# A change to a kernel

A Trainium2 kernel in raw Bass. Each change is traced through the code before it is run; then its result is given, and at the end why.

## The inputs

From the reference program:

~~~python
D_MODEL = 1024
BATCH = 1
SEQ = 256
DEPTH = 2
EPS = 1e-6
ROPE_THETA = 10000.0
MIX_WIDTH = 1024
RET_HEADS = 4
RET_HEAD_DIM = 128
RET_WIDTH = RET_HEADS * RET_HEAD_DIM
RET_CHUNK = 128
HGRN_HEADS = 4
HGRN_DK = 128
HGRN_DV = 128
HGRN_WIDTH = HGRN_HEADS * HGRN_DK
HGRN_CHUNK = 64
AB_IN = 4 * RET_WIDTH + 4 * HGRN_WIDTH
SB_HEADS = 4
SB_HEAD_DIM = 128
SB_WIDTH = SB_HEADS * SB_HEAD_DIM
DIFF_HEADS = 4
DIFF_QK_DIM = 64
DIFF_V_DIM = 128
DIFF_WIDTH = DIFF_HEADS * DIFF_V_DIM
CD_IN = 3 * SB_WIDTH + 3 * DIFF_WIDTH
Q_BLOCK = 128
N_GROUPS = 4
EXPERTS_PER_GROUP = 8
N_EXPERTS = N_GROUPS * EXPERTS_PER_GROUP
TOP_K = 2
EXPERT_FF = 512
ROW_BLOCK = 256
kernel_name = "hybrid_ret_hgrn2_stickbreak_diffattn_hiermoe"
F32 = jnp.float32
~~~

The reference program's inputs, by name, type and shape:

~~~text
x: float32 [1, 256, 1024]
positions: int32 [1, 256]
norm_mix: float32 [2, 1024]
norm_ffn: float32 [2, 1024]
w_in_ab: float32 [1, 1024, 4096]
w_out_ab: float32 [1, 1024, 1024]
ret_gnorm: float32 [1, 4, 128]
hgrn_lb_logits: float32 [3, 512]
hgrn_onorm: float32 [1, 4, 128]
w_in_cd: float32 [1, 1024, 3072]
w_out_cd: float32 [1, 1024, 1024]
diff_qnorm: float32 [1, 64]
diff_knorm: float32 [1, 64]
diff_lam_q1: float32 [1, 64]
diff_lam_k1: float32 [1, 64]
diff_lam_q2: float32 [1, 64]
diff_lam_k2: float32 [1, 64]
diff_subln: float32 [1, 128]
router_group_w: float32 [2, 1024, 4]
router_group_b: float32 [2, 4]
router_expert_w: float32 [2, 1024, 32]
router_expert_b: float32 [2, 32]
w_gate: float32 [2, 32, 1024, 512]
w_up: float32 [2, 32, 1024, 512]
w_down: float32 [2, 32, 512, 1024]
~~~

## The kernel

This version passes the check below. Parts that the changes do not touch are left out, as marked.

~~~python
from contextlib import ExitStack
import math
import numpy as np
import concourse.bass as bass
from concourse import mybir
ALU = mybir.AluOpType
ACT = mybir.ActivationFunctionType
F32 = mybir.dt.float32
I32 = mybir.dt.int32
AX = mybir.AxisListType.X
P = 128
SEQ = 256
D = 1024
LOG_EXP = "natural_log_exp_and_others"
TC = SEQ // P
KC = D // P
HEADS = 4
HD = 128
GROUP_W = HEADS * HD
EPS = 1e-6
SUB = 16
NSUB = SEQ // SUB
N_GROUPS = 4
PER_GROUP = 8
N_EXPERTS = N_GROUPS * PER_GROUP
FF = 512
FC = FF // P
SLOTS = 64
PAIRS = N_EXPERTS // 2
OVER_ROUNDS = SEQ // SLOTS - 1
FIRST_CONSTS = P + 96
N_SMALL = 20
RING = 6
UNIT = 4096
UNITS_IN = (8, 6)
UNITS_OUT = 2
UNITS_PAIR = 6
BIG = 1e30
LAM_INIT = 0.8 - 0.6 * math.exp(-0.3 * 1)
TWO_PI_HI = 6.28125
TWO_PI_LO = 2 * math.pi - 6.28125
ROUND = 1.5 * 2.0 ** 23
F_FLOOR = math.exp(-10.0)
K_FLOOR = 1e-18
SCALE = HD ** -0.5
SCALE_DIFF = 64 ** -0.5
TRI = 384
BLOCKS = ((5, 4, 0, 1, 2, 6, 3, 7), (0, 1, 3, 4, 5, 2))
TURNED = ((5, 4), (0, 1))
ROOTS = ((2, 2), (20, 8), (28, 8), (2, 2), (2, 2), (44, 16), (44, 16), (44, 8), (2, 2))
def shape_constants():
    p = np.arange(P)[:, None]
# ... lines 53 to 73 left out
    for name, a in parts.items():
        where[name] = (at, at + a.shape[1])
        at += a.shape[1]
    return np.ascontiguousarray(np.concatenate([a.astype(np.float32) for a in parts.values()], 1)), where
class InTurn:
    def __init__(self, eng, sem, base=0):
        self.eng, self.sem, self.base, self.n = eng, sem, base, 0
    def __call__(self, instruction):
        self.n += 1
        instruction.then_inc(self.sem, 1)
        self.eng.wait_ge(self.sem, self.base + self.n)
def build(nc, t, where, const_width, stop_after=4):
    with ExitStack() as ctx:
        def sb(name, shape, dt=F32):
            return ctx.enter_context(nc.sbuf_tensor(name, shape, dt))
        def sem(name):
            return ctx.enter_context(nc.semaphore(name))
        ring = sb("ring", [P, RING, UNIT])
        consts = sb("consts", [P, const_width])
        x = sb("x", [P, TC, D])
        h = sb("h", [P, TC, KC, P])
        hT = sb("hT", [P, KC, SEQ])
        mixed = sb("mixed", [P, TC, D])
        gain = sb("gain", [P, D])
        small = sb("small", [P, 96])
        pos_i = sb("pos_i", [P, TC], I32)
        rope = sb("rope", [P, 2, TC, 96])
        psum = ctx.enter_context(nc.psum_tensor("psum", [P, 8, 512], F32))
        def const(name):
            return consts[:, where[name][0]:where[name][1]]
        ident, before, from_on = const("ident"), const("before"), const("from_on")
        ones = const("ones")
        sin_t, cos_t = rope[:, 0], rope[:, 1]
        arena_w = 12416
        arena = sb("arena", [P, arena_w])
        taken = {}
        def part(who, width, shape=None, **dims):
            a = taken.get(who, 0)
            taken[who] = a + width
            assert taken[who] <= arena_w, (who, taken)
            v = arena[:, a:a + width]
            return v.rearrange(shape, **dims) if shape else v
        qT = part("mix", 1024, "p (h t) -> p h t", h=HEADS)
        kT = part("mix", 1024, "p (h t) -> p h t", h=HEADS)
        q2T = part("mix", 1024, "p (h t) -> p h t", h=HEADS)
        k2T = part("mix", 1024, "p (h t) -> p h t", h=HEADS)
        val = part("mix", 1024, "p (c n) -> p c n", c=TC)
        val2 = part("mix", 1024, "p (c n) -> p c n", c=TC)
        st = part("mix", 2 * TRI, "p (b n) -> p b n", b=2)
        keep_mix = taken["mix"]
        cumf = part("mix", 1024, "p (h t) -> p h t", h=HEADS)
        tmp = part("mix", 1024)
        st2 = part("mix", HEADS * TRI, "p (h n) -> p h n", h=HEADS)
        ke0 = h[:, :, :, :].rearrange("p a b s -> p (a b) s")
        ke1 = part("mix", NSUB // 2 * P, "p (i s) -> p i s", s=P)
        taken["mix1"] = keep_mix
        h_flat = h[:, :, :, :].rearrange("p a b s -> p (a b s)")
        sta = h_flat[:, 0:HEADS * TRI].rearrange("p (h n) -> p h n", h=HEADS)
        sbe = h_flat[:, HEADS * TRI:(HEADS + 1) * TRI]
        sbz = part("mix1", 2 * TRI, "p (b n) -> p b n", b=2)
        sbl = part("mix1", TRI)
        dss = part("mix1", 4 * TRI, "p (b c n) -> p b c n", b=2, c=2)
        dff = part("mix1", 2 * TRI, "p (b n) -> p b n", b=2)
        tmp1 = part("mix1", 1024)
        tmp2 = part("mix1", 1024)
        xT = part("moe", KC * P, "p (c s) -> p c s", c=KC)
        sel = part("moe", TC * P, "p (c s) -> p c s", c=TC)
        selw = part("moe", TC * P, "p (c s) -> p c s", c=TC)
        spread = part("moe", TC * P, "p (c t) -> p c t", c=TC)
        sig = part("moe", FF)
        act_h = part("moe", FF, "p (c s) -> p c s", c=FC)
        actT = part("moe", FC * P, "p (c s) -> p c s", c=FC)
        y_sb = part("moe", D)
        rt = part("moe", 2048)
        rank = part("moe", TC * (N_EXPERTS + 2), "p (c e) -> p c e", c=TC)
        wtab = part("moe", TC * (N_EXPERTS + 2), "p (c e) -> p c e", c=TC)
        picked = part("moe", TC * N_EXPERTS, "p (c e) -> p c e", c=TC)
        rw = sb("rw", [P, 2, KC, 36])
        rb = sb("rb", [P, 2, 36])
        gcol = sb("gcol", [P, 2, KC])
        lbt = sb("lbt", [P, 3, HEADS])
        lbw = sb("lbw", [P, 4, HEADS])
        retg = sb("retg", [P, 2, GROUP_W])
        dg = sb("dg", [P, 2, 64])
        dlam = sb("dlam", [P, 4, 64])
        subln = sb("subln", [P, HD])
        over_i = sb("over_i", [P, 2], I32)
        names = ["small_landed", "x_landed", "first_landed", "pos_landed", "lb_landed", "gain_landed", "gain_used", "unit_used", "stored",
                 "act_turn", "dve_turn", "rope_args", "rope_ready", "zeroed", "pos_ready",
                 "squares", "normed", "h_turned", "hT_ready", "lb_in", "lb_exp",
                 "f_sig", "keys_log", "f_ready", "f_log", "cum_ready", "q_sig", "mid_in", "mid_exp", "qe_ready",
                 "ke_ready", "scores_done", "st_ready", "pv_done", "sq_out", "out_used",
                 "roped", "turned", "turned_sb", "val_ready", "gate_sig", "gated", "mix_turned", "mixT_ready",
                 "out_first", "added", "finished", "finished_first",
                 "stick_abs", "stick_log", "stick_l", "stick_r", "stick_arg", "stick_a",
                 "diff_in", "diff_max", "diff_exp", "diff_a", "diff_turned", "diff_aT", "lam_dot", "lam_exp",
                 "logits_done", "group_max", "group_exp", "top_diff", "top_exp", "picked_ready", "ranks_done",
                 "route_ready", "norm_sq", "root_in", "root_out", "router_ready"]
        S = {n: sem(n) for n in names}
        proj_used = [sem(f"proj_used{i}") for i in range(2)]
        landed = [sem(f"landed{i}") for i in range(RING)]
        over_landed = {(l, i): sem(f"over{l}_landed{i}") for l in range(2) for i in range(RING)}
        MOE_NAMES = ["sel_ready", "gathered", "xT_ready", "sig_ready", "act_ready",
                     "turned", "actT_ready", "y_ready", "spread_done", "round_done", "added",
                     "turn", "used"]
        M = {l: {n: sem(f"moe{l}_{n}") for n in MOE_NAMES} for l in range(2)}
        block = ctx.enter_context(nc.Block())
        def unit_base(layer):
            return layer * (UNITS_IN[0] + UNITS_OUT + UNITS_PAIR * PAIRS)
        def moe_base(layer):
            return unit_base(layer) + UNITS_IN[layer] + UNITS_OUT
        def wait_unit(eng, u):
            eng.wait_ge(landed[u % RING], 16 * (u // RING + 1))
        def and_wait(eng, instruction, signal, value):
            instruction.then_inc(signal, 1)
            eng.wait_ge(signal, value)
        def proj(g):
            return psum[:, 2 * (g % 2):2 * (g % 2) + 2, :]
        def wait_projected(eng, n):
            eng.wait_ge(S["unit_used"], n if n <= UNITS_IN[0] else unit_base(1) + n - UNITS_IN[0])
        def flat(a):
            return a.rearrange("p a b -> p (a b)")
        def heads(a):
            return a.rearrange("p c (h d) -> p c h d", h=HEADS)
        @block.sync
        def _(sp):
            w_in = (t["w_in_ab"], t["w_in_cd"])
            w_out = (t["w_out_ab"], t["w_out_cd"])
            def load_unit(u, dst_cols, src):
                if u >= RING:
                    sp.wait_ge(S["unit_used"], u - RING + 1)
                sp.dma_start(dst_cols(ring[:, u % RING, :]), src).then_inc(landed[u % RING], 16)
            def pair_units(layer, pair):
                for w, rows in (("w_gate", KC), ("w_up", KC), ("w_down", FC)):
                    for e in range(2):
                        yield t[w][layer, bass.ds(2 * pair + e, 1)].rearrange("a (p c) n -> p (a c n)", c=rows)
            sp.dma_start(x[:, :, :], t["x"].rearrange("b (c p) d -> p (b c) d", p=P)).then_inc(S["x_landed"], 16)
            sp.dma_start(consts[:, 0:FIRST_CONSTS], t["consts"][:, 0:FIRST_CONSTS]).then_inc(S["first_landed"], 16)
            sp.dma_start(gain[:, :], t["norm_mix"][0:1, :].broadcast_to([P, D])).then_inc(S["gain_landed"], 16)
            def load_in(layer, n):
                b = BLOCKS[layer][n]
                src = w_in[layer][0].rearrange("(p c) n -> p c n", c=KC)[:, :, b * 512:(b + 1) * 512]
                load_unit(unit_base(layer) + n, lambda s: s.rearrange("p (c n) -> p c n", c=KC), src)
            load_in(0, 0)
            with nc.allow_non_contiguous_dma("small tables"):
                sp.dma_start(pos_i[:, :], t["positions"].rearrange("b (c p) -> p (b c)", p=P)).then_inc(S["pos_landed"], 16)
                sp.dma_start(lbt[:, :, :], t["hgrn_lb_logits"].rearrange("r (h p) -> p r h", p=P)).then_inc(S["lb_landed"], 16)
# ... lines 221 to 233 left out
                for l in range(2):
                    small_loads.append((gcol[:, l, :], t["norm_ffn"][l].rearrange("(c p) -> p c", p=P)))
                    small_loads.append((rw[:, l, :, 0:4], t["router_group_w"][l].rearrange("(c p) n -> p c n", p=P)))
                    small_loads.append((rw[:, l, :, 4:36], t["router_expert_w"][l].rearrange("(c p) n -> p c n", p=P)))
                    small_loads.append((rb[:, l, 0:4], t["router_group_b"][l:l + 1, :].broadcast_to([P, 4])))
                    small_loads.append((rb[:, l, 4:36], t["router_expert_b"][l:l + 1, :].broadcast_to([P, 32])))
                for dst, src in small_loads:
                    sp.dma_start(dst, src).then_inc(S["small_landed"], 16)
            assert len(small_loads) == N_SMALL
            for layer in range(2):
                base = unit_base(layer)
                for n in range(2 if layer == 0 else 0, UNITS_IN[layer]):
                    load_in(layer, n)
                sp.wait_ge(S["gain_used"], 2 * layer + 1)
                sp.dma_start(gain[:, :], t["norm_ffn"][layer:layer + 1, :].broadcast_to([P, D])).then_inc(S["gain_landed"], 16)
                for n in range(UNITS_OUT):
                    src = w_out[layer][0, 512 * n:512 * (n + 1), :].rearrange("(c p) n -> p c n", p=P)
                    load_unit(base + UNITS_IN[layer] + n, lambda s: s.rearrange("p (c n) -> p c n", c=4), src)
                mb = moe_base(layer)
                with sp.Fori(0, PAIRS) as i:
                    for j, src in enumerate(pair_units(layer, i)):
                        sp.wait_ge(S["unit_used"], i * UNITS_PAIR + (mb + 2 * (j // 2) + 2 - RING))
                        sp.dma_start(ring[:, (mb + j) % RING, :], src).then_inc(landed[(mb + j) % RING], 16)
                sp.wait_ge(S["route_ready"], layer + 1)
                count = sp.value_load(over_i[0:1, layer:layer + 1], min_val=0, max_val=SEQ)
                with sp.If(count > SLOTS):
                    sp.wait_ge(S["unit_used"], mb + UNITS_PAIR * PAIRS)
                    m = M[layer]
                    for j, src in enumerate(pair_units(layer, 0)):
                        sp.dma_start(ring[:, j, :], src).then_inc(over_landed[layer, j], 16)
                    def over_pair(n, pair):
                        for j, src in enumerate(pair_units(layer, pair)):
                            sp.wait_ge(m["used"], (n - 1) * UNITS_PAIR + (2 * (j // 2) + 2))
                            sp.dma_start(ring[:, j, :], src).then_inc(over_landed[layer, j], 16)
                    with sp.Fori(1, PAIRS) as i:
                        over_pair(i, i)
                    with sp.Fori(1, OVER_ROUNDS) as r:
                        with sp.Fori(0, PAIRS) as i:
                            over_pair(r * PAIRS + i, i)
                    sp.wait_ge(m["used"], OVER_ROUNDS * PAIRS * UNITS_PAIR)
                with sp.Else():
                    sp.nop()
                if layer == 0:
# ... lines 277 to 281 left out
        ACC, GATE, UP, YB = 0, 4, 5, 6
        def wait_pair(eng, layer, rnd, i, units):
            if isinstance(rnd, int):
                eng.wait_ge(S["unit_used"], i * UNITS_PAIR + (moe_base(layer) + units))
            else:
                eng.wait_ge(M[layer]["used"], (rnd - 1) * (PAIRS * UNITS_PAIR) + i * UNITS_PAIR + units)
        def moe_pe(pe, layer, over, rnd):
            m = M[layer]
            n17, n16 = rnd * (PAIRS + 1), rnd * PAIRS
            mb = moe_base(layer)
            def gather():
                for c in range(KC):
                    for tc in range(TC):
                        mm = pe.matmul(psum[:, YB + c // 4, (c % 4) * P:(c % 4 + 1) * P], h[:, tc, c, :],
                                       sel[:, tc, :], start=tc == 0, stop=tc == TC - 1)
                mm.then_inc(m["gathered"], 1)
            def spread_back():
                for tc in range(TC):
                    for n in range(2):
                        mm = pe.matmul(psum[:, ACC + 2 * tc + n, :], spread[:, tc, :],
                                       y_sb[:, 512 * n:512 * (n + 1)], start=False, stop=False,
                                       skip_group_check=True)
                mm.then_inc(m["spread_done"], 1)
            def unit(i, j):
                if over:
                    pe.wait_ge(over_landed[layer, j], ((rnd - 1) * PAIRS + i + 1) * 16)
                    return ring[:, j, :]
                u = mb + j
                pe.wait_ge(landed[u % RING], i * 16 + 16 * (u // RING + 1))
                return ring[:, u % RING, :]
            used = m["used"] if over else S["unit_used"]
            pe.wait_ge(m["y_ready"], 2 * (n17 + 1))
            for b in range(4):
                pe.matmul(psum[:, ACC + b, :], spread[:, 0, :], y_sb[:, 0:512], start=True, stop=False,
                          skip_group_check=True)
            pe.wait_ge(m["sel_ready"], n17 + 1)
            pe.wait_ge(S["normed"], TC * (2 * layer + 2))
            gather()
            with pe.Fori(0, PAIRS) as i:
                pe.wait_ge(m["xT_ready"], n17 + i + 1)
                for bank, w in ((GATE, 0), (UP, 2)):
                    wa = unit(i, w).rearrange("p (c n) -> p c n", c=KC)
                    wb = unit(i, w + 1).rearrange("p (c n) -> p c n", c=KC)
                    for c in range(KC):
                        pe.matmul(psum[0:SLOTS, bank, :], xT[:, c, 0:SLOTS], wa[:, c, :],
                                       start=c == 0, stop=c == KC - 1)
                        mm = pe.matmul(psum[SLOTS:P, bank, :], xT[:, c, SLOTS:P], wb[:, c, :],
                                       start=c == 0, stop=c == KC - 1)
                    mm.then_inc(used, 2)
                pe.wait_ge(m["y_ready"], 2 * (n17 + i + 1))
                spread_back()
                pe.wait_ge(m["sel_ready"], n17 + i + 2)
                gather()
                pe.wait_ge(m["act_ready"], n16 + i + 1)
                for c in range(FC):
                    pe.transpose(psum[:, GATE, c * P:(c + 1) * P], act_h[:, c, :], ident)
                for tc in range(TC):
                    mm = pe.transpose(psum[:, UP, tc * P:(tc + 1) * P], selw[:, tc, :], ident)
                mm.then_inc(m["turned"], 1)
                pe.wait_ge(m["actT_ready"], n16 + i + 1)
                pe.wait_ge(m["xT_ready"], n17 + i + 2)
                wa = unit(i, 4).rearrange("p (c n) -> p c n", c=FC)
                wb = unit(i, 5).rearrange("p (c n) -> p c n", c=FC)
                for n in range(2):
                    for c in range(FC):
                        pe.matmul(psum[0:SLOTS, YB + n, :], actT[:, c, 0:SLOTS],
                                       wa[:, c, 512 * n:512 * (n + 1)], start=c == 0, stop=c == FC - 1)
                        mm = pe.matmul(psum[SLOTS:P, YB + n, :], actT[:, c, SLOTS:P],
                                       wb[:, c, 512 * n:512 * (n + 1)], start=c == 0, stop=c == FC - 1)
                mm.then_inc(used, 2)
            pe.wait_ge(m["y_ready"], 2 * (n17 + PAIRS + 1))
            spread_back()
        def moe_act(act, layer, over, rnd):
            m = M[layer]
            n17, n16 = rnd * (PAIRS + 1), rnd * PAIRS
            def keep_gathered():
                nc.scalar.copy(xT, psum[:, YB:YB + 2, :].rearrange("p b (c s) -> p (b c) s", s=P)).then_inc(m["xT_ready"], 1)
            act.wait_ge(m["gathered"], n17 + 1)
            keep_gathered()
            with act.Fori(0, PAIRS) as i:
                wait_pair(act, layer, rnd, i, 2)
                nc.scalar.activation(sig, psum[:, GATE, :], ACT.Sigmoid).then_inc(m["sig_ready"], 1)
                act.wait_ge(m["gathered"], n17 + i + 2)
                keep_gathered()
                act.wait_ge(m["turned"], n16 + i + 1)
                nc.scalar.copy(actT, psum[:, GATE, :].rearrange("p (c s) -> p c s", c=FC))
                nc.scalar.copy(spread, psum[:, UP, 0:TC * P].rearrange("p (c s) -> p c s", c=TC)).then_inc(m["actT_ready"], 1)
                wait_pair(act, layer, rnd, i, 6)
                nc.scalar.copy(y_sb[:, 0:512], psum[:, YB, :]).then_inc(m["y_ready"], 1)
        def clear_outputs(layer):
            nc.vector.memset(y_sb, 0.0).then_inc(M[layer]["y_ready"], 1)
            nc.vector.memset(flat(spread), 0.0).then_inc(M[layer]["y_ready"], 1)
        def moe_dve(dve, layer, over, rnd, after_one_hots=None):
            m = M[layer]
            n17, n16 = rnd * (PAIRS + 1), rnd * PAIRS
            STEPS = 1
            def one_hots(pair):
                for e in range(2):
                    for tc in range(TC):
                        r = nc.vector.tensor_scalar(sel[:, tc, e * SLOTS:(e + 1) * SLOTS], const("iota"),
                                                    rank[:, tc, bass.ds(pair * 2 + e, 1)], small[:, 2 + tc:3 + tc],
                                                    ALU.is_equal, ALU.mult)
                r.then_inc(m["sel_ready"], 1)
            def weighted(pair):
                for e in range(2):
                    for tc in range(TC):
                        r = nc.vector.tensor_scalar(selw[:, tc, e * SLOTS:(e + 1) * SLOTS], const("iota"),
                                                    rank[:, tc, bass.ds(pair * 2 + e, 1)],
                                                    wtab[:, tc, bass.ds(pair * 2 + e, 1)], ALU.is_equal, ALU.mult)
                return r
            if after_one_hots is None:
                clear_outputs(layer)
# ... lines 394 to 397 left out
            with dve.Fori(0, PAIRS) as i:
# ... lines 399 to 405 left out
                nc.vector.tensor_tensor(act_h.rearrange("p c s -> p s c"), psum[:, UP, :].rearrange("p (s c) -> p s c", c=FC),
                                        sig.rearrange("p (s c) -> p s c", c=FC), ALU.mult).then_inc(m["act_ready"], 1)
                dve.wait_ge(m["turned"], n16 + i + 1)
                weighted(i + 1)
                wait_pair(dve, layer, rnd, i, 6)
                nc.vector.tensor_copy(y_sb[:, 512:1024], psum[:, YB + 1, :]).then_inc(m["y_ready"], 1)
            dve.wait_ge(m["spread_done"], n17 + PAIRS + 1)
            for tc in range(TC):
                r = nc.vector.tensor_tensor(x[:, tc, :], x[:, tc, :], flat(psum[:, 2 * tc:2 * tc + 2, :]), ALU.add)
            and_wait(dve, r, m["added"], rnd + 1)
        roots_asked, roots_taken = [], []
        def inverse_root(dve, instruction, turn, col, count):
            assert ROOTS[len(roots_asked)] == (col, count)
            roots_asked.append((col, count))
            instruction.then_inc(S["root_in"], 1)
            dve.wait_ge(S["root_out"], len(roots_asked))
            v, y, z = small[:, col:col + count], small[:, 64:64 + count], small[:, 80:80 + count]
            turn(nc.vector.tensor_tensor(z, y, y, ALU.mult))
            turn(nc.vector.tensor_tensor(z, z, v, ALU.mult))
            turn(nc.vector.tensor_scalar(z, z, -0.5, 1.5, ALU.mult, ALU.add))
            turn(nc.vector.tensor_tensor(v, y, z, ALU.mult))
        def take_root(act, turn):
            col, count = ROOTS[len(roots_taken)]
            roots_taken.append(col)
            act.wait_ge(S["root_in"], len(roots_taken))
            y = small[:, 64:64 + count]
            turn(nc.scalar.activation(y, small[:, col:col + count], ACT.Ln))
            nc.scalar.activation(y, y, ACT.Exp, scale=-0.5).then_inc(S["root_out"], 1)
        def norm_act(act, n):
            for tc in range(TC):
                if n % 2 == 1:
                    act.wait_ge(S["added"], (n - 1) + tc + 1)
                nc.scalar.activation(mixed[:, tc, :], x[:, tc, :], ACT.Square,
                                     accum_out=small[:, tc:tc + 1]).then_inc(S["squares"], 1)
        def norm_root(dve, turn, n):
            dve.wait_ge(S["squares"], TC * (n + 1))
            inverse_root(dve, nc.vector.tensor_scalar(small[:, 2:4], small[:, 0:2], 1.0 / D, EPS, ALU.mult, ALU.add), turn, 2, 2)
        def norm_apply(dve, n):
            dve.wait_ge(S["gain_landed"], 16 * (n + 1))
            for tc in range(TC):
                nc.vector.scalar_tensor_tensor(
                    h[:, tc].rearrange("p c q -> p q c"), x[:, tc, :].rearrange("p (q c) -> p q c", c=KC),
                    small[:, 2 + tc:3 + tc], gain[:, :].rearrange("p (q c) -> p q c", c=KC),
                    ALU.mult, ALU.mult).then_inc(S["normed"], 1)
            dve.wait_ge(S["normed"], TC * (n + 1))
            nc.vector.memset(small[:, 4:5], 0.0).then_inc(S["gain_used"], 1)
        def turn_h(pe, n):
            for tc in range(TC):
                pe.wait_ge(S["added"] if n % 2 else S["normed"], TC * (n // 2 if n % 2 else n) + tc + 1)
                for c in range(KC):
                    src = x[:, tc, c * P:(c + 1) * P] if n % 2 else h[:, tc, c, :]
                    mm = pe.transpose(psum[:, c // 2, (c % 2) * SEQ + tc * P:(c % 2) * SEQ + (tc + 1) * P], src, ident)
            mm.then_inc(S["h_turned"], 1)
        def turn_mixed(pe, half):
            for tc in range(TC):
                for c in range(4):
                    mm = pe.transpose(psum[:, c // 2, (c % 2) * SEQ + tc * P:(c % 2) * SEQ + (tc + 1) * P],
                                      mixed[:, tc, (4 * half + c) * P:(4 * half + c + 1) * P], ident)
            mm.then_inc(S["mix_turned"], 1)
        def keep_mixT(half, copy):
            return copy(hT[:, 4 * half:4 * half + 4, :].rearrange("p (b c) t -> p b (c t)", b=2), psum[:, 0:2, :])
        def keep_hT(half, copy):
            return copy(hT[:, 4 * half:4 * half + 4, :].rearrange("p (b c) t -> p b (c t)", b=2),
                        psum[:, 2 * half:2 * half + 2, :])
        @block.tensor
        def _(pe):
            def project(layer, n):
# ... lines 473 to 484 left out
                else:
                    for tc in range(TC):
                        for c in range(KC):
                            mm = pe.matmul(banks[:, tc, :], hT[:, c, tc * P:(tc + 1) * P], w[:, c, :],
                                           start=c == 0, stop=c == KC - 1)
                mm.then_inc(S["unit_used"], 1)
            def causal(bank, q, k):
                pe.matmul(psum[:, bank, 0:SEQ], k[:, 0:P], q, start=True, stop=True)
                return pe.matmul(psum[:, bank, SEQ:TRI], k[:, P:SEQ], q[:, P:SEQ], start=True, stop=True)
            def attend(bank, hd, s, v):
                cols = slice(hd * HD, (hd + 1) * HD)
                pe.matmul(psum[:, bank, cols], s[:, 0:P], v[:, 0, cols], start=True, stop=True)
                pe.matmul(psum[:, bank + 1, cols], s[:, P:SEQ], v[:, 0, cols], start=True, stop=False)
                mm = pe.matmul(psum[:, bank + 1, cols], s[:, SEQ:TRI], v[:, 1, cols], start=False, stop=True)
                mm.then_inc(S["pv_done"], 1)
            def turn_roped(col):
                for hd in range(HEADS):
                    for tc in range(TC):
                        mm = pe.transpose(psum[:, 6 + hd // 2, (hd % 2) * SEQ + tc * P:(hd % 2) * SEQ + (tc + 1) * P],
                                          mixed[:, tc, col + hd * HD:col + (hd + 1) * HD], ident)
                mm.then_inc(S["turned"], 1)
            def project_out(layer):
                for half in range(2):
                    pe.wait_ge(S["gated"], 2 * layer + half + 1)
                    if half == 0:
                        pe.wait_ge(proj_used[0], (4, 7)[layer])
# ... lines 511 to 515 left out
                    for tc in range(TC):
# ... lines 517 to 521 left out
                        if half == 1 and tc == 0:
                            mm.then_inc(S["out_first"], 1)
                    mm.then_inc(S["unit_used"], 1)
            def route_and_experts(layer):
                n = 2 * layer + 1
# ... lines 527 to 551 left out
            def next_scores():
                nonlocal k
                if k >= 2:
                    pe.wait_ge(S["st_ready"], k - 1)
                k += 1
                return 4 + (k - 1) % 2
            def scores_hgrn(hd):
                pe.wait_ge(S["qe_ready"], 1)
                pe.wait_ge(S["ke_ready"], hd + 1)
                bank = next_scores()
                for i in range(NSUB):
                    q = q2T[:, hd, i * SUB:(i + 1) * SUB]
                    mm = pe.matmul(psum[:, bank, i * SUB:(i + 1) * SUB], ke0[:, i, :], q, start=True, stop=True)
                    if i >= NSUB // 2:
                        mm = pe.matmul(psum[:, bank, SEQ - P + i * SUB:SEQ - P + (i + 1) * SUB], ke1[:, i - NSUB // 2, :], q,
                                       start=True, stop=True)
                mm.then_inc(S["scores_done"], 1)
            def scores_ret(hd):
                bank = next_scores()
                causal(bank, qT[:, hd, :], kT[:, hd, :]).then_inc(S["scores_done"], 1)
# ... lines 572 to 604 left out
            def stick_scores(hd):
                if hd >= 1:
                    pe.wait_ge(S["stick_abs"], hd)
                else:
                    pe.wait_ge(S["turned_sb"], 4)
                causal(4, qT[:, hd, :], kT[:, hd, :]).then_inc(S["scores_done"], 1)
            def stick_sums(hd):
                pe.wait_ge(S["stick_l"], hd + 1)
                if hd >= 1:
                    pe.wait_ge(S["stick_arg"], hd)
                pe.matmul(psum[:, 5, 0:SEQ], from_on, sbl[:, 0:SEQ], start=True, stop=False, skip_group_check=True)
                pe.matmul(psum[:, 5, P:SEQ], ones[:, 0:P], sbl[:, SEQ:TRI], start=False, stop=True, skip_group_check=True)
                mm = pe.matmul(psum[:, 5, SEQ:TRI], from_on, sbl[:, SEQ:TRI], start=True, stop=True, skip_group_check=True)
                mm.then_inc(S["stick_r"], 1)
            def diff_scores(hd):
                if hd >= 1:
                    pe.wait_ge(S["diff_in"], hd)
                for part_ in range(2):
                    rows = slice(64 * part_, 64 * part_ + 64)
                    pe.matmul(psum[:, 6 + part_, 0:P], q2T[rows, hd, 0:P], k2T[rows, hd, 0:P], start=True, stop=True)
                    mm = pe.matmul(psum[:, 6 + part_, P:TRI], q2T[rows, hd, P:SEQ], k2T[rows, hd, :], start=True, stop=True)
                mm.then_inc(S["scores_done"], 1)
            def diff_turn(hd):
                pe.wait_ge(S["diff_a"], hd + 1)
                if hd >= 2:
                    pe.wait_ge(S["diff_aT"], hd - 1)
                a = dff[:, hd % 2, :]
                pe.transpose(psum[:, hd % 2, 0:P], a[:, 0:P], ident)
                pe.transpose(psum[:, hd % 2, P:SEQ], a[:, P:SEQ], ident)
                pe.transpose(psum[:, hd % 2, SEQ:TRI], a[:, SEQ:TRI], ident).then_inc(S["diff_turned"], 1)
# ... lines 635 to 671 left out
        def _(act):
            turn = InTurn(act, S["act_turn"])
            def take_over_rounds(layer):
                with act.If(act.value_load(over_i[0:1, layer:layer + 1], min_val=0, max_val=SEQ) > SLOTS):
                    with act.Fori(0, OVER_ROUNDS) as r:
                        moe_act(act, layer, 1, r + 1)
                with act.Else():
                    act.nop()
            def keep_turned(dst, n):
                act.wait_ge(S["turned"], n)
                nc.scalar.copy(dst.rearrange("p (b a) t -> p b (a t)", b=2), psum[:, 6:8, :]).then_inc(S["turned_sb"], 1)
            def hT_half(n):
                act.wait_ge(S["h_turned"], n + 1)
                keep_hT(0, nc.scalar.copy).then_inc(S["hT_ready"], 1)
            def finish_mixer(layer):
                act.wait_ge(S["mix_turned"], 2 * layer + 1)
                keep_mixT(0, nc.scalar.copy).then_inc(S["mixT_ready"], 1)
                nc.scalar.preload_act_table_set(LOG_EXP)
                norm_act(act, 2 * layer + 1)
                hT_half(2 * layer + 1)
                take_root(act, turn)
            def route(layer):
                act.wait_ge(S["group_max"], layer + 1)
                nc.scalar.activation(rt[:, 0:8], rt[:, 0:8], ACT.Exp).then_inc(S["group_exp"], 1)
                act.wait_ge(S["top_diff"], layer + 1)
                nc.scalar.activation(rt[:, 8:10], rt[:, 8:10], ACT.Exp).then_inc(S["top_exp"], 1)
                nc.scalar.preload_act_table(ACT.Sigmoid)
            def keep_values(dst, g, ready):
                wait_projected(act, g + 1)
                nc.scalar.copy(flat(dst), flat(proj(g))).then_inc(S["val_ready"], 1)
                act.wait_ge(S["val_ready"], ready)
                nc.scalar.copy(small[0:1, 61:62], small[0:1, 60:61]).then_inc(proj_used[g % 2], 1)
# ... lines 704 to 728 left out
            def decayed_keys(hd):
                if hd == 0:
                    act.wait_ge(S["zeroed"], 1)
                    act.wait_ge(S["keys_log"], 1)
                else:
                    act.wait_ge(S["scores_done"], hd)
                for dst, s0, i0 in ((ke0, 0, 0), (ke1, P, NSUB // 2)):
                    for i in range(i0, NSUB):
                        n = min(P, SUB * (i + 1) - s0)
                        ins = nc.scalar.activation(dst[:, i - i0, 0:n], k2T[:, hd, s0:s0 + n], ACT.Exp, scale=-1.0,
                                                   bias=cumf[:, hd, SUB * i + SUB // 2 - 1:SUB * i + SUB // 2])
                ins.then_inc(S["ke_ready"], 1)
# ... lines 741 to 775 left out
            def stick_softplus(hd):
                act.wait_ge(S["stick_abs"], hd + 1)
                turn(nc.scalar.activation(sbe, sbe, ACT.Exp, scale=-1.0))
                nc.scalar.activation(sbe, sbe, ACT.Ln, bias=1.0).then_inc(S["stick_log"], 1)
            def stick_exp(hd):
                act.wait_ge(S["stick_arg"], hd + 1)
                nc.scalar.activation(sta[:, hd, :], sta[:, hd, :], ACT.Exp).then_inc(S["stick_a"], 1)
            def diff_squares(n):
                wait_projected(act, 11 + n)
                if n == 1:
                    act.wait_ge(S["roped"], 3)
                nc.scalar.activation(tmp1, flat(proj(10 + n)), ACT.Square).then_inc(S["norm_sq"], 1)
            def diff_exp(hd):
                act.wait_ge(S["diff_max"], hd + 1)
                s = dss[:, hd % 2]
                at = 16 * (hd % 2)
                for tc, cols in enumerate((slice(0, P), slice(P, TRI))):
                    for c in range(2):
                        j = at + 2 * tc + c
                        ins = nc.scalar.activation(s[:, c, cols], s[:, c, cols], ACT.Exp, bias=small[:, 8 + j:9 + j],
                                                   accum_out=small[:, 12 + j:13 + j])
                ins.then_inc(S["diff_exp"], 1)
            def diff_keep(hd):
                act.wait_ge(S["diff_turned"], hd + 1)
                nc.scalar.copy(st[:, hd % 2, :], psum[:, hd % 2, 0:TRI]).then_inc(S["diff_aT"], 1)
# ... lines 801 to 832 left out
        def _(pool):
# ... lines 834 to 836 left out
            for layer in range(2):
                pool.wait_ge(S["gain_landed"], 16 * (2 * layer + 2))
                for tc in range(TC):
                    pool.wait_ge(S["added"], 2 * layer + tc + 1)
                    nc.gpsimd.tensor_tensor(
                        h[:, tc].rearrange("p c q -> p q c"), x[:, tc, :].rearrange("p (q c) -> p q c", c=KC),
                        gain[:, :].rearrange("p (q c) -> p q c", c=KC), ALU.mult).then_inc(S["normed"], 1)
                pool.wait_ge(S["normed"], TC * (2 * layer + 2))
                nc.gpsimd.memset(small[:, 62 + layer:63 + layer], 0.0).then_inc(S["gain_used"], 1)
        @block.vector
        def _(dve):
            turn = InTurn(dve, S["dve_turn"])
            V = nc.vector
            def hT_half(n):
                dve.wait_ge(S["h_turned"], n + 1)
                keep_hT(1, V.tensor_copy).then_inc(S["hT_ready"], 1)
            def finish_mixer(layer):
                dve.wait_ge(S["mix_turned"], 2 * layer + 2)
                keep_mixT(1, V.tensor_copy).then_inc(S["mixT_ready"], 1)
                for tc in range(TC):
                    if tc == 0:
                        dve.wait_ge(S["out_first"], layer + 1)
                    else:
                        dve.wait_ge(S["unit_used"], moe_base(layer))
                    V.tensor_tensor(x[:, tc, :], x[:, tc, :], flat(psum[:, 4 + 2 * tc:6 + 2 * tc, :]),
                                    ALU.add).then_inc(S["added"], 1)
                dve.wait_ge(S["added"], 2 * layer + 2)
                hT_half(2 * layer + 1)
                norm_root(dve, turn, 2 * layer + 1)
            def rope_by_head(src, dst, width, cols, t1, t2):
                half = width // 2
                n = GROUP_W // width
                x1, x2 = src[:, :, :, 0:half], src[:, :, :, half:width]
                for_all = lambda tab: tab[:, :, cols].unsqueeze(2).broadcast_to([P, TC, n, half])
                c, s = for_all(cos_t), for_all(sin_t)
                turn(V.tensor_tensor(t1, x1, c, ALU.mult))
                turn(V.tensor_tensor(t2, x2, s, ALU.mult))
                turn(V.tensor_tensor(dst[:, :, :, 0:half], t1, t2, ALU.subtract))
                turn(V.tensor_tensor(t1, x2, c, ALU.mult))
                turn(V.tensor_tensor(t2, x1, s, ALU.mult))
                return V.tensor_tensor(dst[:, :, :, half:width], t1, t2, ALU.add)
            def inverse_rms(squares, col, count, width):
                r = small[:, col:col + count]
                turn(V.tensor_reduce(r, squares, AX, ALU.add))
                inverse_root(dve, V.tensor_scalar(r, r, 1.0 / width, EPS, ALU.mult, ALU.add), turn, col, count)
                return r
            def route(layer):
                def r3(at, n):
                    return rt[:, at:at + TC * n].rearrange("p (c n) -> p c n", c=TC)
                def over(a, n):
                    return a.unsqueeze(2).broadcast_to([P, TC, n])
                logits, gm, gs = r3(64, 36), rt[:, 10:12], rt[:, 12:14]
# ... lines 889 to 900 left out
                turn(V.tensor_reduce(gm, logits[:, :, 0:4], AX, ALU.max))
                and_wait(dve, V.tensor_tensor(gl, logits[:, :, 0:4], over(gm, 4), ALU.subtract), S["group_max"], layer + 1)
                falling = const("falling").unsqueeze(1).broadcast_to([P, TC, 32])
                def one(a, tc):
                    return a[:, tc:tc + 1]
                def first_at(hot, values, top, n):
                    for tc in range(TC):
                        r = V.scalar_tensor_tensor(hot[:, tc], values[:, tc], one(top, tc), falling[:, tc, 0:n],
                                                   ALU.is_equal, ALU.mult)
                    turn(r)
                    turn(V.tensor_reduce(sc, hot, AX, ALU.max))
# ... lines 912 to 933 left out
                r.then_inc(S["picked_ready"], 1)
                V.tensor_tensor(rt[:, 8:10], m2, m1, ALU.subtract).then_inc(S["top_diff"], 1)
                dve.wait_ge(S["picked_ready"], layer + 1)
                turn(V.tensor_tensor(hot2, picked, hot1, ALU.subtract))
# ... lines 938 to 942 left out
                and_wait(dve, V.tensor_copy(over_i[:, layer:layer + 1], sc[:, 0:1]), S["route_ready"], layer + 1)
            def gates(layer):
                def r3(at, n):
                    return rt[:, at:at + TC * n].rearrange("p (c n) -> p c n", c=TC)
# ... lines 947 to 962 left out
            def take_over_rounds(layer):
                with dve.If(dve.value_load(over_i[0:1, layer:layer + 1], min_val=0, max_val=SEQ) > SLOTS):
                    with dve.Fori(0, OVER_ROUNDS) as r:
                        m = M[layer]
                        V.tensor_scalar(rank[:, :, :], rank[:, :, :], -float(SLOTS), None, ALU.add).then_inc(m["round_done"], 1)
                        dve.wait_ge(m["round_done"], r + 1)
                        moe_dve(dve, layer, 1, r + 1)
                with dve.Else():
                    dve.nop()
# ... lines 972 to 1025 left out
            def rope_ret(g, col):
                wait_projected(dve, g + 1)
                t12 = tmp.rearrange("p (a c h d) -> p a c h d", a=2, c=TC, h=HEADS)
                and_wait(dve, rope_by_head(heads(proj(g)), heads(mixed[:, :, col:col + GROUP_W]), HD, slice(0, 64),
                                           t12[:, 0], t12[:, 1]), S["roped"], g - 1)
                V.memset(small[:, 4:5], 0.0).then_inc(proj_used[g % 2], 1)
            def mask(k, dst, table):
                dve.wait_ge(S["scores_done"], k + 1)
                V.tensor_tensor(dst, psum[:, 4 + k % 2, 0:TRI], table, ALU.mult).then_inc(S["st_ready"], 1)
            def silu_gate(g, dst):
                dve.wait_ge(S["gate_sig"], g - 5)
                and_wait(dve, V.tensor_tensor(dst, flat(proj(g)), dst, ALU.mult), proj_used[g % 2], 4)
            def gated_norm(which, bank, col):
                dve.wait_ge(S["sq_out"], which + 1)
                r = inverse_rms(tmp.rearrange("p (n d) -> p n d", d=HD), 20 + 8 * which, 8, HD)
                out = mixed[:, :, col:col + GROUP_W]
                o = heads(psum[:, bank:bank + 2, :])
                and_wait(dve, V.tensor_tensor(heads(out), o, r.rearrange("p (c h) -> p c h", c=TC).unsqueeze(3)
                                              .broadcast_to([P, TC, HEADS, HD]), ALU.mult), S["out_used"], which + 1)
                g = retg[:, which, :].unsqueeze(1).broadcast_to([P, TC, GROUP_W])
                turn(V.tensor_tensor(out, out, g, ALU.mult))
            def gate_it(which, gate, col):
                out = mixed[:, :, col:col + GROUP_W]
                V.tensor_tensor(out, out, gate.rearrange("p h t -> p (h t)").rearrange("p (c n) -> p c n", c=TC),
                                ALU.mult).then_inc(S["gated"], 1)
            decay = lambda hd: const("decay")[:, hd * TRI:(hd + 1) * TRI]
            rope_ret(2, 0)
# ... lines 1053 to 1084 left out
            def stick_in(hd):
                dve.wait_ge(S["scores_done"], 8 + hd + 1)
                turn(V.tensor_scalar(sbz[:, 0, :], psum[:, 4, 0:TRI], SCALE, None, ALU.mult))
                and_wait(dve, V.scalar_tensor_tensor(sbe, sbz[:, 0, :], -1.0, sbz[:, 0, :], ALU.mult, ALU.max), S["stick_abs"], hd + 1)
            def stick_l(hd):
                dve.wait_ge(S["stick_log"], hd + 1)
                turn(V.scalar_tensor_tensor(sbl, sbz[:, 0, :], 0.0, sbe, ALU.max, ALU.add))
                and_wait(dve, V.tensor_tensor(sbl, sbl, const("strict"), ALU.mult), S["stick_l"], hd + 1)
                turn(V.tensor_tensor(sbz[:, 1, :], sbz[:, 0, :], const("strict_add"), ALU.add))
            def stick_out(hd):
                dve.wait_ge(S["stick_r"], hd + 1)
                and_wait(dve, V.tensor_tensor(sta[:, hd, :], sbz[:, 1, :], psum[:, 5, 0:TRI], ALU.subtract),
                         S["stick_arg"], hd + 1)
            def qk_norm_rope(n):
# ... lines 1099 to 1107 left out
                t12 = tmp2.rearrange("p (a c h d) -> p a c h d", a=2, c=TC, d=32)
                and_wait(dve, rope_by_head(y, by(mixed[:, :, n * GROUP_W:(n + 1) * GROUP_W]), 64, slice(64, 96),
                                           t12[:, 0], t12[:, 1]), S["roped"], 3 + n)
            def diff_in(hd):
                dve.wait_ge(S["scores_done"], (12, 13, 14, 15)[hd] + 1)
                s = dss[:, hd % 2]
                for c in range(2):
                    r = V.scalar_tensor_tensor(s[:, c, :], psum[:, 6 + c, 0:TRI], SCALE_DIFF, const("causal_add"),
                                               ALU.mult, ALU.add)
                and_wait(dve, r, S["diff_in"], hd + 1)
                at = 8 + 16 * (hd % 2)
                turn(V.tensor_reduce(small[:, at:at + 2], s[:, :, 0:P], AX, ALU.max))
                turn(V.tensor_reduce(small[:, at + 2:at + 4], s[:, :, P:TRI], AX, ALU.max))
                V.tensor_scalar(small[:, at:at + 4], small[:, at:at + 4], -1.0, None, ALU.mult).then_inc(S["diff_max"], 1)
# ... lines 1122 to 1147 left out
            dve.wait_ge(S["pv_done"], 3 * HEADS)
            V.tensor_copy(mixed[:, :, 0:GROUP_W], psum[:, 4:6, :]).then_inc(S["gated"], 1)
            for hd in range(HEADS):
                diff_out(hd)
# ... lines 1152 to 1159 left out
            for tc in range(TC):
                r = V.tensor_tensor(mixed[:, tc, GROUP_W:D].rearrange("p (h d) -> p h d", d=HD),
                                    mixed[:, tc, GROUP_W:D].rearrange("p (h d) -> p h d", d=HD),
                                    subln[:, :].unsqueeze(1).broadcast_to([P, HEADS, HD]), ALU.mult)
            r.then_inc(S["gated"], 1)
            finish_mixer(1)
            route(1)
# ... lines 1167 to 1170 left out
PARAMS = ["x", "positions", "norm_mix", "norm_ffn", "w_in_ab", "w_out_ab", "ret_gnorm", "hgrn_lb_logits",
# ... lines 1172 to 1174 left out
def kernel(**inputs):
# ... lines 1176 to 1181 left out
    t = {n[3:]: nc.dram_tensor(n, a.shape, mybir.dt.from_np(a.dtype), kind="ExternalInput").ap()
         for n, a in arrays.items()}
    t["out"] = nc.dram_tensor("out", (1, SEQ, D), F32, kind="ExternalOutput").ap()
# ... lines 1185 to 1188 left out
~~~

## The check

Each version is built for the chip and then run in the instruction-level simulator with its race detector on. The run must end, and the outputs must be finite and agree with the reference within bounds. A version can fail by a data race, a semaphore race, a deadlock, NaN or inf, wrong values, a read of memory that it has not written, or a refusal by the build. The simulator fills memory that was never written with NaN and refuses most reads of bytes that still belong to an earlier tile.

## Change 1, to the kernel above

~~~diff
--- before.py
+++ after.py
@@ -31,6 +31,7 @@
 FIRST_CONSTS = P + 96
 N_SMALL = 20
 RING = 6
+EXTRA = 2
 UNIT = 4096
 UNITS_IN = (8, 6)
 UNITS_OUT = 2
@@ -136,18 +137,19 @@
         dff = part("mix1", 2 * TRI, "p (b n) -> p b n", b=2)
         tmp1 = part("mix1", 1024)
         tmp2 = part("mix1", 1024)
-        xT = part("moe", KC * P, "p (c s) -> p c s", c=KC)
+        extra = [part("moe", UNIT) for _ in range(EXTRA)]
         sel = part("moe", TC * P, "p (c s) -> p c s", c=TC)
         selw = part("moe", TC * P, "p (c s) -> p c s", c=TC)
         spread = part("moe", TC * P, "p (c t) -> p c t", c=TC)
         sig = part("moe", FF)
-        act_h = part("moe", FF, "p (c s) -> p c s", c=FC)
-        actT = part("moe", FC * P, "p (c s) -> p c s", c=FC)
         y_sb = part("moe", D)
-        rt = part("moe", 2048)
+        rt = part("moe", 512)
         rank = part("moe", TC * (N_EXPERTS + 2), "p (c e) -> p c e", c=TC)
         wtab = part("moe", TC * (N_EXPERTS + 2), "p (c e) -> p c e", c=TC)
         picked = part("moe", TC * N_EXPERTS, "p (c e) -> p c e", c=TC)
+        xT = mixed[:, 0, :].rearrange("p (c s) -> p c s", c=KC)
+        act_h = mixed[:, 1, 0:FF].rearrange("p (c s) -> p c s", c=FC)
+        actT = mixed[:, 1, FF:2 * FF].rearrange("p (c s) -> p c s", c=FC)
         rw = sb("rw", [P, 2, KC, 36])
         rb = sb("rb", [P, 2, 36])
         gcol = sb("gcol", [P, 2, KC])
@@ -172,6 +174,7 @@
         S = {n: sem(n) for n in names}
         proj_used = [sem(f"proj_used{i}") for i in range(2)]
         landed = [sem(f"landed{i}") for i in range(RING)]
+        extra_landed = [sem(f"extra_landed{i}") for i in range(EXTRA)]
         over_landed = {(l, i): sem(f"over{l}_landed{i}") for l in range(2) for i in range(RING)}
         MOE_NAMES = ["sel_ready", "gathered", "xT_ready", "sig_ready", "act_ready",
                      "turned", "actT_ready", "y_ready", "spread_done", "round_done", "added",
@@ -182,8 +185,11 @@
             return layer * (UNITS_IN[0] + UNITS_OUT + UNITS_PAIR * PAIRS)
         def moe_base(layer):
             return unit_base(layer) + UNITS_IN[layer] + UNITS_OUT
+        def fills(u):
+            beside = [moe_base(l) + UNITS_PAIR * (PAIRS - 1) + j for l in range(2) for j in range(EXTRA)]
+            return u // RING + 1 - sum(v < u and (u - v) % RING == 0 for v in beside)
         def wait_unit(eng, u):
-            eng.wait_ge(landed[u % RING], 16 * (u // RING + 1))
+            eng.wait_ge(landed[u % RING], 16 * fills(u))
         def and_wait(eng, instruction, signal, value):
             instruction.then_inc(signal, 1)
             eng.wait_ge(signal, value)
@@ -250,10 +256,20 @@
                     src = w_out[layer][0, 512 * n:512 * (n + 1), :].rearrange("(c p) n -> p c n", p=P)
                     load_unit(base + UNITS_IN[layer] + n, lambda s: s.rearrange("p (c n) -> p c n", c=4), src)
                 mb = moe_base(layer)
-                with sp.Fori(0, PAIRS) as i:
+                def load_pair(i, units):
                     for j, src in enumerate(pair_units(layer, i)):
-                        sp.wait_ge(S["unit_used"], i * UNITS_PAIR + (mb + 2 * (j // 2) + 2 - RING))
-                        sp.dma_start(ring[:, (mb + j) % RING, :], src).then_inc(landed[(mb + j) % RING], 16)
+                        if j in units:
+                            sp.wait_ge(S["unit_used"], i * UNITS_PAIR + (mb + 2 * (j // 2) + 2 - RING))
+                            sp.dma_start(ring[:, (mb + j) % RING, :], src).then_inc(landed[(mb + j) % RING], 16)
+                gates = list(pair_units(layer, PAIRS - 1))[0:EXTRA]
+                load_pair(0, range(0, 5))
+                sp.wait_ge(S["gated"], 2 * (layer + 1))
+                for j in range(EXTRA):
+                    sp.dma_start(extra[j], gates[j]).then_inc(extra_landed[j], 16)
+                load_pair(0, range(5, UNITS_PAIR))
+                with sp.Fori(1, PAIRS - 1) as i:
+                    load_pair(i, range(UNITS_PAIR))
+                load_pair(PAIRS - 1, range(EXTRA, UNITS_PAIR))
                 sp.wait_ge(S["route_ready"], layer + 1)
                 count = sp.value_load(over_i[0:1, layer:layer + 1], min_val=0, max_val=SEQ)
                 with sp.If(count > SLOTS):
@@ -307,7 +323,10 @@
                     pe.wait_ge(over_landed[layer, j], ((rnd - 1) * PAIRS + i + 1) * 16)
                     return ring[:, j, :]
                 u = mb + j
-                pe.wait_ge(landed[u % RING], i * 16 + 16 * (u // RING + 1))
+                if isinstance(i, int) and j < EXTRA:
+                    pe.wait_ge(extra_landed[j], 16 * (layer + 1))
+                    return extra[j]
+                pe.wait_ge(landed[u % RING], i * 16 + 16 * fills(u))
                 return ring[:, u % RING, :]
             used = m["used"] if over else S["unit_used"]
             pe.wait_ge(m["y_ready"], 2 * (n17 + 1))
@@ -317,7 +336,7 @@
             pe.wait_ge(m["sel_ready"], n17 + 1)
             pe.wait_ge(S["normed"], TC * (2 * layer + 2))
             gather()
-            with pe.Fori(0, PAIRS) as i:
+            def pair(i):
                 pe.wait_ge(m["xT_ready"], n17 + i + 1)
                 for bank, w in ((GATE, 0), (UP, 2)):
                     wa = unit(i, w).rearrange("p (c n) -> p c n", c=KC)
@@ -349,6 +368,13 @@
                         mm = pe.matmul(psum[SLOTS:P, YB + n, :], actT[:, c, SLOTS:P],
                                        wb[:, c, 512 * n:512 * (n + 1)], start=c == 0, stop=c == FC - 1)
                 mm.then_inc(used, 2)
+            if over:
+                with pe.Fori(0, PAIRS) as i:
+                    pair(i)
+            else:
+                with pe.Fori(0, PAIRS - 1) as i:
+                    pair(i)
+                pair(PAIRS - 1)
             pe.wait_ge(m["y_ready"], 2 * (n17 + PAIRS + 1))
             spread_back()
         def moe_act(act, layer, over, rnd):
~~~

### Trace

1. Hunks in order.
- `EXTRA = 2` is added.
- Arena "moe" gains `extra` (2 × 4096) and loses `xT`, `act_h`, `actT`; `rt` shrinks from 2048 to 512. The three removed names become views of `mixed`.
- Semaphores `extra_landed[0..1]` are added.
- `fills(u)` replaces `u // RING + 1` in `wait_unit` and in the expert `unit`.
- SP: pair 0 is split at unit 5, with two DMAs into `extra` between the parts. Pairs 1..14 loop, and pair 15 loads only units 2..5 into the ring.
- PE: `unit` returns `extra[j]` for a Python-int pair with j < 2. The loop runs 0..14, then `pair(15)`. Over rounds keep the full loop.

2. Arena layout. `extra` takes 0–4096 and 4096–8192, then sel 8192–8448, selw –8704, spread –8960, sig –9472, y_sb –10496, rt –11008, rank –11076, wtab –11144, picked –11208. That is under 12416, so the assertion in `part` holds. Nothing new is taken from SBUF, and two semaphores are small beside the 256 on the core, of which some are reserved.

3. Views of `mixed`. `mixed[:, 0, :]` has 1024 columns, which is KC·128 for `xT`. `mixed[:, 1, 0:512]` and `[512:1024]` match FC·128. Partition steps remain one row and inner dimensions stay in the row. PE reads them as operands, DVE writes `act_h`, ACT writes `xT` and `actT`; all are SBUF accesses that these engines may make.

4. Could an older use of `mixed` still be live when the experts write it? PE reads it in `turn_mixed`; DVE waits `mix_turned` ≥ 2·layer+2. ACT's Square writes both halves after `added`, and DVE waits `squares` in `norm_root` before its later `act_h` write. ACT's own Square and its later `xT` copy are separated by `root_in`, which DVE raises only after `squares`. The printed accesses are ordered.

5. Could the next layer's Square overwrite `xT` or `actT` too early? It reads `x`, which DVE updates only after `spread_done` ≥ n17+17. PE raises that after pair 15's matmuls, and PE matmuls complete in program order. The ACT wait before norm 2 is in omitted lines, but Square already needs the updated `x` there, and that update lies behind every expert read of `mixed`. The same holds after over rounds.

6. Do the DMAs into arena 0–8192 hit live mixer data? The region holds qT, kT, q2T, k2T, val, val2, st, cumf and part of tmp in layer 0; in layer 1 it also holds sbz, sbl and the start of dss. SP first issues unit j=4, whose wait is `unit_used` ≥ mb+6−6 = mb: 10 in layer 0, 114 in layer 1. That requires PE to have finished `project_out`, hence all its attention reads. Then `sp.wait_ge(S["gated"], 2 * (layer + 1))` needs 2, then 4. Each layer contributes two gated increments, the last on DVE's final gated product. ACT's squares and exponentials were consumed before the last of those products. Both orders exist before the DMA.

7. Does that new wait create a cycle? PE waits for gated 2·layer+1 and +2 inside `project_out`, before its last `unit_used` increment. Thus when j=4 has passed, gated is already reached. Units 0..3 wait only for mb−4 and mb−2, as before. Output weights are issued earlier. Unit 5 follows the extras, whose issue waits for nothing else. No cycle appears.

8. Ring counts, layer 0, mb=10. Loop trip 0: u=10..15, `fills(10)`=2, `fills(12)`=3, no subtraction. Trip 7 adds 7·16. Trip 14 uses units 94..99. At pair 15, units 100 and 101 would have gone to slots 4 and 5; instead PE waits `extra_landed[j]` ≥ 16. Units 102..105 still use slots 0..3 with 15·16 added.

9. Layer 1. Base is 106. Slot 4 has received 4,10,…,94: 16 loads. `fills(106)` = 18−1 = 17, the next load, and 107 likewise. Unit 108 is slot 0: 19−0 = 19, matching 0,6,…,102 (18 loads) plus one. Expert base 114: `fills(114)`=20. `fills(118)` = 20−1 = 19, slot 4 having 16+106+112+118 = 19. At pair 15, units 204 and 205 are skipped (slots 0 and 1) and nothing later uses `landed` there. Counts agree.

10. Can a refill race? Unit 106 waits `unit_used` ≥ 101, beyond the real last user 94 of slot 4. PE still adds 2 after the GATE bank in pair 15, so 102 is reached; ACT's and DVE's `wait_pair` values stay valid. Pair 15, j=2,3 waits for 15·6+mb−2, the previous pair's up units; j=4,5 for its down units. Over rounds first wait for mb+96 and keep `over_landed`.

11. `extra_landed` in layer 1 must be 32. One DMA per layer gives 16 each, and the second is issued after gated 4, long after PE consumed the first. There is no mixed count. Mixer writes of layer 1 into 0–8192 follow PE's wait for the extras and its final pair, through the update of `x`.

12. Operands and tracing. `list(pair_units(layer, 15))[0:2]` gives `w_gate` experts 30 and 31, shape [128, 4096], equal to `extra[j]`. PE calls `unit(15, 0)` and `unit(15, 1)` for exactly these. Inside Fori `i` is a runtime value and not int, so `isinstance` picks `extra` only in the peeled pair. `sel_ready` n17+17, `y_ready` 2·16 and `xT_ready` 17 are the old last-trip values.

13. Moved small buffers. Printed `rt` uses end at 136; the remaining offsets in `route` and `gates` are omitted, so whether 512 columns suffice is not shown. rt, rank and wtab now lie over ke1, or tmp1 in layer 1; spread lies over tmp or dss, y_sb over st2 or dff. PE and ACT uses of these precede each layer's last gated product. The first-round caller of `clear_outputs` is omitted; if it ran much earlier than the route, the new addresses could matter. Printed lines show no such call.

14. Weighing: no printed line gives a race, hang or miscount. The riskiest new access is the DMA into `extra` during the change from mixer to experts. It is closed by the j=4 wait on `unit_used` ≥ mb together with the gated wait. The residue is the unseen `rt` offsets and the place of `clear_outputs`. The forecast is a pass.

Verdict before the run: it passes the check (chance of passing: 82 in 100).

### Result

The version passed the check.

## Why change 1 passed

A near version failed with a data race:

~~~text
RaceCondition: Single-core race (core 0)
WRITE(arena) without proper synchronization with prior op WRITE(arena) which is Activation instruction #126, but this WRITE is only synchronized with Activation instructions through #122. The current op is SDMA packets on HWDGE queue of SP (qSPDynamicHW) engines 0,1,2,3,4,5,6,7,8,9,10,11,12,13,14,15 (#40 on engine 0).
Prior Instruction I-2278 : ACT Activation wait:S[unit_used]>=8 out=[dt.float32@arena_set:[[12416, 128], [1, 1024]]] in=[dt.float32@psum_set+1024:[[4096, 128], [1, 1024]], 0, 1, 0] func=ActivationFunctionType.Sigmoid  update:S[gate_sig]++1
[cut]
~~~

From that version to this one:

~~~diff
--- before.py
+++ after.py
@@ -263,10 +263,8 @@
                             sp.dma_start(ring[:, (mb + j) % RING, :], src).then_inc(landed[(mb + j) % RING], 16)
                 gates = list(pair_units(layer, PAIRS - 1))[0:EXTRA]
-                load_pair(0, range(0, 4))
-                sp.wait_ge(S["gated"], 2 * layer + 1)
-                sp.dma_start(extra[0], gates[0]).then_inc(extra_landed[0], 16)
-                load_pair(0, range(4, 5))
+                load_pair(0, range(0, 5))
                 sp.wait_ge(S["gated"], 2 * (layer + 1))
-                sp.dma_start(extra[1], gates[1]).then_inc(extra_landed[1], 16)
+                for j in range(EXTRA):
+                    sp.dma_start(extra[j], gates[j]).then_inc(extra_landed[j], 16)
                 load_pair(0, range(5, UNITS_PAIR))
                 with sp.Fori(1, PAIRS - 1) as i:
~~~

The easiest break is the DMA into `extra[0]`, arena columns 0 to 4095, where layer 0 mixer data still lives. The near version issued it after `sp.wait_ge(S["gated"], 2 * layer + 1)`, that is gated ≥ 1, with the preceding units 2 and 3 asking only unit_used ≥ 8.

The message names the pair: the SP queue's write against ACT I-2278, a Sigmoid that waits unit_used ≥ 8, reads PSUM from column 1024 (`proj(7)`) and writes 1024 arena columns, with no offset printed, so likely from 0. It raises gate_sig. Neither PE's eighth projection nor the first gated product says that this Sigmoid has finished.

Here both extras follow `load_pair(0, range(0, 5))`, whose unit 4 needs unit_used ≥ 10, and `sp.wait_ge(S["gated"], 2 * (layer + 1))`, gated ≥ 2. `silu_gate` waits `S["gate_sig"], g - 5`, 2 for g = 7, and `gate_it` then reads the gate and raises gated. That this product is the second one is likely; its call is left out. PE also waits gated 2 in `project_out` before its last increment.

The deciding rule comes from the message and the code: a DMA that overwrites a region last written and read by compute on other engines needs a wait reached through the last writer and reader there.

On a chip. No chip run of this version is shown, and a pass in the simulator leaves that open.

The trace in hindsight. The forecast was right. Step 6 decided it, with step 7 tying unit_used ≥ mb to both gated increments. Recounted: mb is 10 and 114, `fills(106)` is 17, `fills(118)` is 19, and `picked` ends at 11208. Step 6 lists "ACT's squares and exponentials" but leaves out the gate Sigmoid, the write that the near version hit; its gated wait covers that too. Steps 4 to 6 partly rested on left-out lines, as did step 13. The pass settles, for the simulator, step 13's doubts about the 512 columns of `rt` and the place of `clear_outputs`. Whether the over rounds ran is not shown.

To carry over. When a prefetch DMA is given a buffer laid over live mixer data, list every engine's last write and read in that span, and check that the count waited for lies after the last of them, not after the first half.
